# FFN entry: the second token tile of x is turned by VectorE block transposes and a DRAM round trip instead of TensorE transposes, with the entry matmuls reordered around it

A Trainium2 kernel in raw Bass, reviewed for correctness before it was run.

## The reference

~~~python
import math
import jax, jax.numpy as jnp
from jax import lax
import numpy as np
D_MODEL = 1024
BATCH = 1
SEQ = 256
DEPTH = 2
MIX_A = 512
SGU_GROUPS = 4
SGU_DG = MIX_A // SGU_GROUPS
CHUNK = 128
N_Q_HEADS = 8
N_KV_HEADS = 2
HEAD_DIM = 64
GQ = N_Q_HEADS // N_KV_HEADS
MIX_B = N_Q_HEADS * HEAD_DIM
MIX_WIDTH = MIX_A + MIX_B
WINDOW = 128
BLOCK = 128
N_BUCKETS = 32
MAX_DISTANCE = 128
D_FF = 2816
IN_COLS = 2 * MIX_A + MIX_B + 2 * N_KV_HEADS * HEAD_DIM
EPS = 1e-6
NEG_INF = -1e30
kernel_name = "hybrid_sgu_swa_macaron_encoder"
def _rmsnorm(x, g):
    x32 = x.astype(jnp.float32)
    inv = lax.rsqrt(jnp.mean(x32 * x32, axis=-1, keepdims=True) + EPS)
    return (x32 * inv).astype(x.dtype) * g
def _swiglu(h, w_in, w_out):
    gu = h @ w_in
    gate, up = jnp.split(gu, 2, axis=-1)
    return (jax.nn.silu(gate) * up) @ w_out
def _t5_bucket(rel):
    nb = N_BUCKETS // 2
    ret = (rel > 0).astype(np.int32) * nb
    n = np.abs(rel)
    max_exact = nb // 2
    large = max_exact + (np.log(np.maximum(n, 1).astype(np.float32) / max_exact)
                         / math.log(MAX_DISTANCE / max_exact) * (nb - max_exact)).astype(np.int32)
    large = np.minimum(large, nb - 1)
    return ret + np.where(n < max_exact, n, large).astype(np.int32)
def _spatial_gating(a_proj, norm_g, w_s, b_s):
    B, S, _ = a_proj.shape
    z = jax.nn.gelu(a_proj)
    u, v = jnp.split(z, 2, axis=-1)
    v = _rmsnorm(v.reshape(B, S, SGU_GROUPS, SGU_DG), norm_g.reshape(SGU_GROUPS, SGU_DG))
    vc = v.reshape(B, S // CHUNK, CHUNK, SGU_GROUPS, SGU_DG)
    s = jnp.einsum('gpq,bcqgd->bcpgd', w_s, vc) + b_s.T[:, :, None]
    return u * s.reshape(B, S, MIX_A)
def _windowed_gqa(q, k, v, q_g, k_g, sink, rel_bias):
    B, S, _ = q.shape
    nB = S // BLOCK
    q = _rmsnorm(q.reshape(B, S, N_Q_HEADS, HEAD_DIM), q_g)
    k = _rmsnorm(k.reshape(B, S, N_KV_HEADS, HEAD_DIM), k_g)
    v = v.reshape(B, S, N_KV_HEADS, HEAD_DIM)
    pad = ((0, 0), (BLOCK, BLOCK), (0, 0), (0, 0))
    kp = jnp.pad(k, pad).reshape(B, nB + 2, BLOCK, N_KV_HEADS, HEAD_DIM)
    vp = jnp.pad(v, pad).reshape(B, nB + 2, BLOCK, N_KV_HEADS, HEAD_DIM)
    kw = jnp.concatenate([kp[:, :-2], kp[:, 1:-1], kp[:, 2:]], axis=2)
    vw = jnp.concatenate([vp[:, :-2], vp[:, 1:-1], vp[:, 2:]], axis=2)
    qb = q.reshape(B, nB, BLOCK, N_KV_HEADS, GQ, HEAD_DIM)
    s = jnp.einsum('bnqhgd,bnkhd->bnhgqk', qb, kw).astype(jnp.float32) * (HEAD_DIM ** -0.5)
    rel = np.arange(3 * BLOCK)[None, :] - BLOCK - np.arange(BLOCK)[:, None]
    bias = rel_bias[_t5_bucket(rel)]
    bias = jnp.transpose(bias, (2, 0, 1)).reshape(N_KV_HEADS, GQ, BLOCK, 3 * BLOCK).astype(jnp.float32)
    key_pos = np.arange(nB)[:, None] * BLOCK + np.arange(3 * BLOCK)[None, :] - BLOCK
    valid = (np.abs(rel) <= WINDOW)[None] & ((key_pos >= 0) & (key_pos < S))[:, None, :]
    s = jnp.where(jnp.asarray(valid)[None, :, None, None], s + bias, NEG_INF)
    sink_l = sink.astype(jnp.float32).reshape(N_KV_HEADS, GQ)[None, None, :, :, None, None]
    m = jnp.maximum(jnp.max(s, axis=-1, keepdims=True), sink_l)
    p = jnp.exp(s - m)
    p = p / (jnp.sum(p, axis=-1, keepdims=True) + jnp.exp(sink_l - m))
    o = jnp.einsum('bnhgqk,bnkhd->bnqhgd', p.astype(vw.dtype), vw)
    return o.reshape(B, S, MIX_B)
def setup_inputs(seed: int = 0) -> dict:
    key = jax.random.key(seed)
    ks = jax.random.split(key, 20)
    f = jnp.float32
    nrm = lambda k, shape, scale: jax.random.normal(k, shape, f) * scale
    gain = lambda k, shape: 1.0 + 0.05 * jax.random.normal(k, shape, f)
    return {
        "x": jax.random.normal(ks[0], (BATCH, SEQ, D_MODEL), f),
        "ffn1_norm": gain(ks[1], (DEPTH, D_MODEL)),
        "ffn1_w_in": nrm(ks[2], (DEPTH, D_MODEL, 2 * D_FF), D_MODEL ** -0.5),
        "ffn1_w_out": nrm(ks[3], (DEPTH, D_FF, D_MODEL), D_FF ** -0.5),
        "mix_norm": gain(ks[4], (DEPTH, D_MODEL)),
        "w_mix_in": nrm(ks[5], (DEPTH, D_MODEL, IN_COLS), D_MODEL ** -0.5),
        "sgu_norm": gain(ks[6], (DEPTH, MIX_A)),
        "sgu_w": nrm(ks[7], (DEPTH, SGU_GROUPS, CHUNK, CHUNK), 0.5 * CHUNK ** -0.5),
        "sgu_b": gain(ks[8], (DEPTH, SGU_GROUPS, CHUNK)),
        "q_norm": gain(ks[9], (DEPTH, HEAD_DIM)),
        "k_norm": gain(ks[10], (DEPTH, HEAD_DIM)),
        "sink": nrm(ks[11], (DEPTH, N_Q_HEADS), 0.5),
        "rel_bias": nrm(ks[12], (N_BUCKETS, N_Q_HEADS), 0.5),
        "w_mix_out": nrm(ks[13], (DEPTH, MIX_WIDTH, D_MODEL), MIX_WIDTH ** -0.5),
        "ffn2_norm": gain(ks[14], (DEPTH, D_MODEL)),
        "ffn2_w_in": nrm(ks[15], (DEPTH, D_MODEL, 2 * D_FF), D_MODEL ** -0.5),
        "ffn2_w_out": nrm(ks[16], (DEPTH, D_FF, D_MODEL), D_FF ** -0.5),
    }
def reference(x, ffn1_norm, ffn1_w_in, ffn1_w_out, mix_norm, w_mix_in, sgu_norm, sgu_w, sgu_b,
              q_norm, k_norm, sink, rel_bias, w_mix_out, ffn2_norm, ffn2_w_in, ffn2_w_out):
    for l in range(DEPTH):
        x = x + 0.5 * _swiglu(_rmsnorm(x, ffn1_norm[l]), ffn1_w_in[l], ffn1_w_out[l])
        h = _rmsnorm(x, mix_norm[l])
        p = h @ w_mix_in[l]
        a_proj = p[..., :2 * MIX_A]
        q = p[..., 2 * MIX_A:2 * MIX_A + MIX_B]
        kv_w = N_KV_HEADS * HEAD_DIM
        k = p[..., 2 * MIX_A + MIX_B:2 * MIX_A + MIX_B + kv_w]
        v = p[..., 2 * MIX_A + MIX_B + kv_w:]
        out_a = _spatial_gating(a_proj, sgu_norm[l], sgu_w[l], sgu_b[l])
        out_b = _windowed_gqa(q, k, v, q_norm[l], k_norm[l], sink[l], rel_bias)
        x = x + jnp.concatenate([out_a, out_b], axis=-1) @ w_mix_out[l]
        x = x + 0.5 * _swiglu(_rmsnorm(x, ffn2_norm[l]), ffn2_w_in[l], ffn2_w_out[l])
    return x
_drawn_inputs = setup_inputs
def setup_inputs(seed=0):
    import zlib
    import numpy as np
    out = dict(_drawn_inputs(seed))
    spreads = {}
    factors = {'sgu_norm': 3.929, 'q_norm': 8.0, 'k_norm': 8.0, 'sink': 8.0}
    for name, (base, spread) in spreads.items():
        noise = np.random.default_rng([zlib.crc32(name.encode()), seed]).standard_normal(out[name].shape)
        drawn = base * np.exp(spread * noise) if base else spread * noise
        out[name] = __import__('jax').numpy.asarray(drawn.astype(out[name].dtype))
    for name, factor in factors.items():
        out[name] = (out[name] * factor).astype(out[name].dtype)
    return out
~~~

## The kernel before

This version passed the check below.

Parts that the change does not touch are left out, as marked.

~~~python
from contextlib import ExitStack
import numpy as np
import concourse.bass as bass
from concourse import mybir
F32 = mybir.dt.float32
F32R = mybir.dt.float32r
BF16 = mybir.dt.bfloat16
ACT = mybir.ActivationFunctionType
ALU = mybir.AluOpType
AX_X = mybir.AxisListType.X
P = 128
EPS = 1e-6
NEG_INF = -1e30
WINDOW = 128
N_BUCKETS = 32
MAX_DISTANCE = 128
SLOTS = 6
RAW = 3
UNIT = 2048
FC = 256
LAYER_POS = 78
EMPTY = 44
BIAS_AFTER = 10
LAYER_UNITS = LAYER_POS - 1
FFN_BASE = (0, 45)
POS_KV, POS_Q, POS_V, POS_U, POS_OUT = 33, 34, 36, 38, 40
OUT_TILES = (4, 6, 0, 2)
RAW_UNITS = tuple(len([p for p in range(LAYER_POS) if p % RAW == r and p != EMPTY]) for r in range(RAW))
# ... lines 29 to 34 left out
def bucket_of(rel):
# ... lines 36 to 40 left out
    return (rel > 0).astype(np.int32) * nb + np.where(n < exact, n, np.minimum(large, nb - 1))
def by_tokens(v):
    return v.rearrange("p k (i n) -> p k i n", n=32)
def by_channel(v):
    return v.rearrange("p (i k n) -> p k i n", i=4, n=32)
def h_as_loaded(v, kk):
# ... lines 47 to 54 left out
FILLS = ["k0", "k1", "q0", "q1", "p0a", "p0b", "p1a", "p1b", "p2a", "p2b", "p3a", "p3b"]
ROW_HALVES = (slice(0, 64), slice(64, 128))
BY_ACT = [n for n in FILLS if not n.endswith("b")]
BY_DVE = [n for n in FILLS if n.endswith("b") or n[0] in "kq"]
PROJ = ["KV", "Q", "V", "U"]
TAKEN = ["KV0", "KV1", "Q0", "Q1", "V0", "V1", "U0", "U1"]
NORMED = ["K0", "K1", "Q0", "Q1", "V0", "V1"]
def encoder(nc, x, ffn1_norm, ffn1_w_in, ffn1_w_out, mix_norm, w_mix_in, sgu_norm, sgu_w, sgu_b,
            q_norm, k_norm, sink, rel_bias, w_mix_out, ffn2_norm, ffn2_w_in, ffn2_w_out, out):
    _, S, D = x.shape
    DEPTH = ffn1_w_in.shape[0]
    DFF = ffn1_w_out.shape[1]
    NCH = DFF // FC
    MIX_A = sgu_norm.shape[1]
    NG = sgu_w.shape[1]
    HD = q_norm.shape[1]
    NH = sink.shape[1]
    KT = D // P
    assert S == 2 * P and NCH == 11 and D == 1024 and MIX_A == 512 and NH == 8 and HD == 64 and NG == 4
    w_in = [w.rearrange("l (k p) n -> l p k n", p=P) for w in (ffn1_w_in, ffn2_w_in)]
    w_out = [w.rearrange("l (k p) n -> l p k n", p=P) for w in (ffn1_w_out, ffn2_w_out)]
    mix_in = w_mix_in.rearrange("l (k p) n -> l p k n", p=P)
    mix_out = w_mix_out.rearrange("l (k p) n -> l p k n", p=P)
    x_tiles = x.rearrange("b (t p) d -> (b t) p d", p=P)
    out_tiles = out.rearrange("b (t p) d -> (b t) p d", p=P)
    RELS = 2 * S - 1
    COPIES = 16
    h_rows = nc.dram_tensor("h_rows", (P, 2 * FC), F32, kind="Internal").ap()
    a_rows = nc.dram_tensor("a_rows", (DEPTH, 2, P, MIX_A), F32, kind="Internal").ap()
    bias_rows = nc.dram_tensor("bias_rows", (NH, COPIES, RELS), F32, kind="Internal").ap()
    with ExitStack() as ctx:
        def sb(name, shape, dt=F32):
            return ctx.enter_context(nc.sbuf_tensor(name, shape, dt))
        def bank(name):
            return ctx.enter_context(nc.psum_tensor(name, [P, 512], F32))
        def sem(name):
            return ctx.enter_context(nc.semaphore(name))
# ... lines 92 to 96 left out
        xT_hi, xT_lo = xT[:, :, 0, :], xT[:, :, 1, :]
        hT_hi = sb("hT_hi", [P, 2, 2, S], F32R)
        hT_lo = sb("hT_lo", [P, 2, 2, S], F32R)
        small = sb("small", [P, 4, FC])
        gate, h = small[:, 0:2, :], small[:, 2:4, :]
        pT = small[:, :, :].rearrange("p (a b) n -> p a (b n)", a=2)
        p_all = pT.rearrange("p a (c n) -> p (a c) n", n=P)
        p_halves = [p_all[:, :, rows_] for rows_ in ROW_HALVES]
        sc = sb("sc", [P, 2, 4, S])
        xg = sc[:, 0, :, :].rearrange("p (a b) n -> p a (b n)", a=2)
        bias = sb("bias", [P, NH, 3 * P])
        qs = sb("qs", [P, 2, MIX_A])
        kv = sb("kv", [P, 2, 4 * HD])
        kd = sb("kd", [P, 2, 2, P])
        qT_hi = sb("qT_hi", [P, 2, 4, P], F32R)
        kT_hi = sb("kT_hi", [P, 2, S], F32R)
        qT_lo = hT_lo[:, :, :, :].rearrange("p t a (b n) -> p t (a b) n", n=P)
        kT_lo = hT_hi[:, 0, :, :].rearrange("p t (g n) -> p t g n", n=P)
        gv = sb("gv", [P, 2, MIX_A])
# ... lines 116 to 122 left out
        NROW = 60
# ... lines 124 to 126 left out
        G_Q, G_K, G_B = 3 * KT, 3 * KT + 1, 3 * KT + 2
# ... lines 128 to 142 left out
        U = [bank("U0"), bank("U1")]
        TR = [bank("TR0"), bank("TR1")]
        GU = (U, TR)
        acc = [[bank("C0"), bank("C1")], [bank("D0"), bank("D1")]]
        C0, C1 = acc[0]
        PROJ_BANK = {"KV0": U[0], "KV1": U[1], "Q0": C0, "Q1": C1, "V0": U[0], "V1": U[1],
                     "U0": acc[1][0], "U1": U[0]}
        PV, SG = acc[1][1], U[1]
        HT = {0: [C1, acc[1][1]], 10: TR}
# ... lines 152 to 176 left out
        hT_psum = sem("hT_psum")
        hT_hi_done = sem("hT_hi_done")
        hT_lo_done = sem("hT_lo_done")
        acc_ready = sem("acc_ready")
        half_sum = sem("half_sum")
        quarter_sum = sem("quarter_sum")
        part_added = sem("part_added")
        x_new = sem("x_new")
        xT_psum = sem("xT_psum")
        xg_done = sem("xg_done")
        xT_hi_done = sem("xT_hi_done")
        xT_lo_done = sem("xT_lo_done")
        ms_done = sem("ms_done")
        inv_done = sem("inv_done")
        proj_ready = sem("proj_ready")
        proj_taken = sem("proj_taken")
        sq_done = sem("sq_done")
        sums_done = sem("sums_done")
        rstd_done = sem("rstd_done")
# ... lines 196 to 237 left out
            return L * (4 * NCH) + j * 4 + (2 * NCH * f + 2 * c + t + 1)
        def n_gu(L, f, c, j=0):
            return L * (2 * NCH) + j * 2 + (NCH * f + c + 1)
        def n_turned(L, f, c, j=0):
            return L * (2 * (NCH - 2)) + j * 2 + ((NCH - 2) * f + c)
        def n_hT(L, f, c, t):
            return L * 8 + (4 * f + (2 if c == 10 else 0) + t + 1)
        def n_tran(L, q, t, half):
            return L * 12 + (4 * q + 2 * t + half + 1)
        def n_x_new(L, ph, t, half):
            return L * 12 + (4 * (ph + 1) + 2 * t + half + 1)
        def n_inv(L, q, t):
            return L * 6 + (2 * q + t + 1)
        def n_of(L, names, name):
            return L * len(names) + (names.index(name) + 1)
        block = ctx.enter_context(nc.Block())
        @block.sync
        def _(sp):
            def load(L, p, parts, j=0):
                sp.wait_ge(lo_ready, n_raw_free(L, p, j))
                sp.sem_inc(turns_sp, 1)
                dst = raw[:, p % RAW, :]
                for d, s in parts(dst):
                    sp.dma_start(d, s).then_inc(unit_loaded[p % RAW], 16)
            def load_in(L, f, c, u, j=0):
                def parts(dst):
# ... lines 264 to 268 left out
            def load_first(L, u, parts=(0, 1)):
                if 0 in parts:
                    sp.wait_ge(lo_ready, n_raw_free(L, u))
                    sp.sem_inc(turns_sp, 1)
                d = raw[:, u, :].rearrange("p (k g n) -> p k g n", k=4, g=2)
# ... lines 274 to 297 left out
            def store_a(L, t):
                sp.wait_ge(a_turned, L * 2 + (t + 1))
                sp.dma_start(a_rows[L, t], qs[:, t, :]).then_inc(a_stored, 16)
            def load_a(L, t):
                sp.wait_ge(a_stored, L * 32 + 16 * (t + 1))
                for j in range(4):
                    src = bass.AP(a_rows.tensor, (2 * L + t) * P * MIX_A + j * P,
# ... lines 305 to 307 left out
            def store_h(L, f, c, j=0):
                sp.wait_ge(h_turned, n_turned(L, f, c, j))
                sp.dma_start(h_rows, h_turns).then_inc(h_stored, 16)
            def load_h(L, f, c, j=0):
                sp.wait_ge(h_stored, 16 * n_turned(L, f, c, j))
                for g in range(4):
                    src = bass.AP(h_rows.tensor, g * P, [[2 * FC, 32], [32 * 2 * FC, 4], [1, P]])
                    sp.dma_start(h_cols[32 * g:32 * g + 32, :].rearrange("p (i n) -> p i n", i=4), src
                                 ).then_inc(h_loaded, 16)
            def ffn_weights(L, f, after):
                def chunk(c, j=0):
                    load_in(L, f, c + 1, 0, j)
                    load_in(L, f, c + 1, 1, j)
                    if c >= 2:
                        store_h(L, f, c - 1, j)
                        load_h(L, f, c - 1, j)
                    load_out(L, f, c, j)
                chunk(0)
                chunk(1)
                if L == 0 and f == 0:
                    load_in(L, f, 3, 0)
                    store_h(L, f, 1)
                    load_in(L, f, 3, 1)
                    load_h(L, f, 1)
                    load_out(L, f, 2)
                    chunk(3)
                    with sp.Fori(0, 3) as j:
                        chunk(4, j)
# ... lines 336 to 344 left out
                load_h(L, f, 9)
            sp.dma_start(xs[:, 0, :], x_tiles[0]).then_inc(x_loaded[0], 16)
            load_first(0, 0)
            load_first(0, 1, (0,))
            sp.dma_start(xs[:, 1, :], x_tiles[1]).then_inc(x_loaded[1], 16)
            load_first(0, 1, (1,))
            for L in range(DEPTH):
# ... lines 352 to 367 left out
            for t, half in ((0, 0), (0, 1), (1, 0)):
                sp.wait_ge(x_new, n_x_new(DEPTH - 1, 2, t, half))
                cols = slice(half * 512, (half + 1) * 512)
                sp.dma_start(out_tiles[t][:, cols], xs[:, t, cols]).then_inc(stored, 16)
            sp.wait_ge(x_new, n_x_new(DEPTH - 1, 2, 1, 1))
            sp.dma_start(out_tiles[1][:, 512:768], xs[:, 1, 512:768]).then_inc(stored, 16)
            sp.wait_ge(stored, 80)
        @block.gpsimd
        def _(pool):
# ... lines 377 to 421 left out
            for L in range(DEPTH):
# ... lines 423 to 427 left out
                pool.dma_start(sgain[:, :], sgu_norm[bass.ds(L, 1), :].partition_broadcast(P)[:, 0, :]).then_inc(mix_params, 16)
                pool.dma_start(sinks[:, :], sink[bass.ds(L, 1), :].partition_broadcast(P)[:, 0, :]).then_inc(mix_params, 16)
                inverse_rms(L, 1, 0)
                inverse_rms(L, 1, 1)
# ... lines 432 to 443 left out
        def _(act):
            def split(L, p, j=0):
                act.wait_ge(unit_loaded[p % RAW], n_loaded(L, p, j))
                act.wait_ge(units_used, n_slot_free(L, p, j))
                act.activation(w_hi[:, p % SLOTS, :], raw[:, p % RAW, :], ACT.Copy).then_inc(hi_ready, 1)
            def split_first(L, p):
                act.wait_ge(first_loaded[p], 32 * (L + 1))
                act.wait_ge(units_used, n_slot_free(L, p))
                act.activation(w_hi[:, p, 0:UNIT // 2], raw[:, p, 0:UNIT // 2], ACT.Copy).then_inc(half_hi, 1)
            def split_rest(L, p):
                act.wait_ge(unit_loaded[p], n_loaded(L, p))
                act.activation(w_hi[:, p, UNIT // 2:], raw[:, p, UNIT // 2:], ACT.Copy).then_inc(hi_ready, 1)
            def silu(L, f, c, t, j=0):
                if t == 0:
                    act.wait_ge(gu_ready, n_gu(L, f, c, j))
# ... lines 459 to 463 left out
            def take_hT(L, f, c, t):
                act.wait_ge(hT_psum, n_hT(L, f, c, t))
                act.activation(hT_hi[:, 0, :, t * P:(t + 1) * P],
                               HT[c][t][:, 0:FC].rearrange("p (k n) -> p k n", k=2), ACT.Copy).then_inc(hT_hi_done, 1)
            def round_h(L, f, c, j=0):
                act.wait_ge(h_loaded, 64 * n_turned(L, f, c, j))
                for kk in range(2):
                    act.activation(h_as_tokens(hT_hi[:, c % 2, kk, :]), h_as_loaded(h_cols, kk), ACT.Copy
                                   ).then_inc(hT_hi_done, 1)
            def sum_squares(L, ph, t):
                if ph < 0:
                    act.wait_ge(x_loaded[t], 16)
                else:
                    act.wait_ge(x_new, n_x_new(L, ph, t, 1))
                if ph >= 0 or t == 1:
                    act.wait_ge(ms_done, n_inv(L, ph + 1, t) - 1)
                act.activation(sq[:, :].bitcast(BF16), xs[:, t, :], ACT.Square, accum_out=ms[:, t:t + 1]).then_inc(ms_done, 1)
            def take_xT(L, q, t, halves=(0, 1)):
                for half in halves:
                    act.wait_ge(xg_done, n_tran(L, q, t, half))
                    act.activation(xT_hi[:, 4 * half:4 * half + 4, t * P:(t + 1) * P],
                                   xg[:, half, :].rearrange("p (k n) -> p k n", k=4), ACT.Copy).then_inc(xT_hi_done, 1)
            def ffn(L, f, after):
                def chunk(c, j=0):
                    split(L, pos_in(f, c + 1, 0), j)
                    if c >= 2:
                        round_h(L, f, c - 1, j)
                    split(L, pos_in(f, c + 1, 1), j)
                    silu(L, f, c, 0, j)
                    silu(L, f, c, 1, j)
                    split(L, pos_out(f, c), j)
                split(L, pos_in(f, 1, 0))
                silu(L, f, 0, 0)
                if L == 0 and f == 0:
                    sum_squares(0, -1, 1)
                    silu(L, f, 0, 1)
                    split(L, pos_in(f, 1, 1))
                else:
                    split(L, pos_in(f, 1, 1))
                    silu(L, f, 0, 1)
                split(L, pos_out(f, 0))
                take_hT(L, f, 0, 0)
                take_hT(L, f, 0, 1)
                chunk(1)
                with act.Fori(0, 4) as j:
                    chunk(2, j)
                    chunk(3, j)
                split(L, pos_out(f, 10))
                round_h(L, f, 9)
# ... lines 513 to 526 left out
                if after is None and L == DEPTH - 1:
                    act.wait_ge(x_new, n_x_new(L, 2, 1, 1) + 1)
                    act.dma_start(out_tiles[1][:, 768:1024], xs[:, 1, 768:1024]).then_inc(stored, 16)
                    return
                sum_squares(L, 2 * f, 0)
                if after is None:
                    if L < DEPTH - 1:
                        take_xT(L, 3, 0)
                else:
                    take_xT(L, 1, 0)
                    split(L, after[2])
                sum_squares(L, 2 * f, 1)
            def take(L, name, dst, func, width):
                t = int(name[-1])
                if t == 0:
                    act.wait_ge(proj_ready, n_of(L, PROJ, name[:-1]))
                else:
                    last = {"KV": POS_KV, "Q": POS_Q + 1, "V": POS_V + 1, "U": POS_U + 1}[name[:-1]]
                    act.wait_ge(units_used, n_used(L, last))
                if name[:-1] == "KV":
                    act.wait_ge(inv_done, n_inv(L, 1, t))
# ... lines 548 to 560 left out
            def evacuate(L, name, dst, width=512, scale=1.0):
# ... lines 562 to 564 left out
                if len(dst.shape) == 3:
                    src = src.rearrange("p (k n) -> p k n", k=dst.shape[1])
                act.activation(dst, src, ACT.Copy, scale=scale).then_inc(tr_act, 1)
            def take_o(L, t):
                act.wait_ge(pv_ready, L * 4 + (2 * t + 2))
                act.activation(xT_hi[:, 4:8, t * P:(t + 1) * P], PV[:, :].rearrange("p (k n) -> p k n", k=4),
                               ACT.Copy).then_inc(o_hi_done, 1)
            def take_a(L, t):
                act.wait_ge(a_loaded[t], (L + 1) * 64)
                act.activation(by_tokens(xT_hi[:, 0:4, t * P:(t + 1) * P]), by_channel(gv[:, t, :]),
                               ACT.Copy).then_inc(a_hi_done, 1)
            def exps(L, r):
                t, half = divmod(r, 2)
# ... lines 578 to 583 left out
                act.activation(esink[:, c:c + 4], sd[:, c:c + 4], ACT.Exp).then_inc(probs_ready, 1)
            act.dma_start(rows[0:2 * KT, :], ffn1_norm.rearrange("l (k p) -> (l k) p", p=P)).then_inc(gain_loaded, 16)
            take_xT(0, 0, 0, (0,))
            split_first(0, 0)
            take_xT(0, 0, 0, (1,))
            split_rest(0, 0)
            split_first(0, 1)
            sum_squares(0, -1, 0)
            for L in range(DEPTH):
                take_xT(L, 0, 1)
                if L == 0:
                    split_rest(0, 1)
                ffn(L, 0, [POS_KV, POS_Q, POS_Q + 1])
                take_xT(L, 1, 1)
                take(L, "KV0", kv[:, 0, :], ACT.Copy, 4 * HD)
                take_squares(L, "K0", 2 * HD)
                split(L, POS_V)
                split(L, POS_V + 1)
                take(L, "KV1", kv[:, 1, :], ACT.Copy, 4 * HD)
                take_squares(L, "K1", 2 * HD)
                split(L, POS_U)
# ... lines 605 to 630 left out
                take_o(L, 1)
                split(L, POS_OUT + 2)
                split(L, POS_OUT + 3)
                take_a(L, 0)
                split(L, FFN_BASE[1])
                take_a(L, 1)
                split(L, FFN_BASE[1] + 1)
                sum_squares(L, 1, 0)
                take_xT(L, 2, 0)
                sum_squares(L, 1, 1)
                take_xT(L, 2, 1)
                ffn(L, 1, None)
        @block.vector
        def _(dve):
            steps = 0
            def step(ins):
                nonlocal steps
                steps += 1
                ins.then_inc(dve_step, 1)
                dve.wait_ge(dve_step, steps)
            def split(L, p, j=0):
                dve.wait_ge(hi_ready, n_unit(L, p, j))
                dve.tensor_tensor(w_lo[:, p % SLOTS, :], raw[:, p % RAW, :], w_hi[:, p % SLOTS, :].bitcast(F32),
                                  ALU.subtract).then_inc(lo_ready, 1)
            def split_first(L, p):
                dve.wait_ge(half_hi, L * 2 + (p + 1))
                dve.tensor_tensor(w_lo[:, p, 0:UNIT // 2], raw[:, p, 0:UNIT // 2], w_hi[:, p, 0:UNIT // 2].bitcast(F32),
                                  ALU.subtract).then_inc(half_lo, 1)
            def split_rest(L, p):
                dve.wait_ge(hi_ready, n_unit(L, p))
                dve.tensor_tensor(w_lo[:, p, UNIT // 2:], raw[:, p, UNIT // 2:], w_hi[:, p, UNIT // 2:].bitcast(F32),
                                  ALU.subtract).then_inc(lo_ready, 1)
            def multiply(L, f, c, t, j=0):
                dve.wait_ge(silu_done, n_ffn(L, f, c, t, j))
                up, silu_ = GU[c % 2][t][:, FC:2 * FC], gate[:, t, :]
# ... lines 666 to 679 left out
            def rest_h(L, f, c, j=0):
                for kk in range(2):
                    dve.wait_ge(hT_hi_done, n_ffn(L, f, c, kk, j))
                    dve.tensor_tensor(h_as_tokens(hT_lo[:, c % 2, kk, :]), h_as_loaded(h_cols, kk),
                                      h_as_tokens(hT_hi[:, c % 2, kk, :]).bitcast(F32), ALU.subtract).then_inc(hT_lo_done, 1)
            def take_hT(L, f, c, t):
                dve.wait_ge(hT_hi_done, n_ffn(L, f, c, t))
                cols = slice(t * P, (t + 1) * P)
                dve.tensor_tensor(hT_lo[:, 0, :, cols], HT[c][t][:, 0:FC].rearrange("p (k n) -> p k n", k=2),
                                  hT_hi[:, 0, :, cols].bitcast(F32), ALU.subtract).then_inc(hT_lo_done, 1)
            def residual(L, ph, t):
                if t == 0:
                    dve.wait_ge(acc_ready, L * 3 + (ph + 1))
                elif ph == 1:
                    dve.wait_ge(units_used, n_used(L, POS_OUT + 3))
                else:
                    if ph == 2 and L == DEPTH - 1:
                        dve.wait_ge(units_used, n_used(L, pos_out(1, 9)))
                        xq = xs[:, 1, 768:1024]
                        dve.scalar_tensor_tensor(out=xq, in0=acc[1][1][:, 256:512], scalar=inv[:, 1:2], in1=xq,
                                                 op0=ALU.mult, op1=ALU.add).then_inc(part_added, 1)
                        dve.wait_ge(part_added, 1)
                    dve.wait_ge(half_sum, L * 2 + (ph // 2 + 1))
                for half in range(2):
                    if t == 1 and half == 1 and ph == 2 and L == DEPTH - 1:
                        for q in range(2):
# ... lines 706 to 710 left out
                            dve.scalar_tensor_tensor(out=xq, in0=(acc[1][1], U[0])[q][:, 0:256],
                                                     scalar=inv[:, 1:2], in1=xq,
                                                     op0=ALU.mult, op1=ALU.add).then_inc(x_new, 1)
                        return
                    if t == 1 and half == 1 and ph != 1:
                        dve.wait_ge(units_used, n_used(L, pos_out(ph // 2, 10)))
                        dve.sem_inc(turns_dve, 1)
                    xh = xs[:, t, half * 512:(half + 1) * 512]
                    dve.scalar_tensor_tensor(out=xh, in0=acc[t][half][:, :], scalar=1.0 if ph == 1 else inv[:, t:t + 1], in1=xh,
                                             op0=ALU.mult, op1=ALU.add).then_inc(x_new, 1)
            def take_xg(L, q, t, half):
                g0 = {0: 2 * KT, 1: 0, 2: KT, 3: 2 * KT}[q]
                dve.wait_ge(xT_psum, n_tran(L, q, t, half))
                if t == 1:
                    dve.wait_ge(xT_lo_done, n_tran(L, q, 0, half))
                gain = gcur[:, g0 + 4 * half:g0 + 4 * half + 4].unsqueeze(2).to_broadcast([P, 4, P])
                dve.tensor_tensor(xg[:, half, :].rearrange("p (k n) -> p k n", k=4),
                                  TR[half][:, :].rearrange("p (k n) -> p k n", k=4), gain, ALU.mult).then_inc(xg_done, 1)
            def take_xT_lo(L, q, t, half):
                dve.wait_ge(xT_hi_done, n_tran(L, q, t, half))
                ks, cols = slice(4 * half, 4 * half + 4), slice(t * P, (t + 1) * P)
                dve.tensor_tensor(xT_lo[:, ks, cols], xg[:, half, :].rearrange("p (k n) -> p k n", k=4),
                                  xT_hi[:, ks, cols].bitcast(F32), ALU.subtract).then_inc(xT_lo_done, 1)
            def take_xT(L, q, t):
                for half in range(2):
                    take_xg(L, q, t, half)
# ... lines 737 to 744 left out
            def ffn(L, f, after):
# ... lines 746 to 750 left out
                        dve.wait_ge(rows_T, 2)
                        step(dve.tensor_copy(gall[:, 2 * KT:NROW], C0[:, 2 * KT:NROW]))
                        dve.sem_inc(gain_taken, 1)
                    split(L, pos_in(f, c + 1, 1), j)
                    multiply(L, f, c, 0, j)
                    multiply(L, f, c, 1, j)
                    turn_h(L, f, c, j)
                    split(L, pos_out(f, c), j)
                split(L, pos_in(f, 1, 0))
                multiply(L, f, 0, 0)
                if L == 0 and f == 0:
                    multiply(L, f, 0, 1)
                    split(L, pos_in(f, 1, 1))
                else:
                    split(L, pos_in(f, 1, 1))
                    multiply(L, f, 0, 1)
                split(L, pos_out(f, 0))
                take_hT(L, f, 0, 0)
                take_hT(L, f, 0, 1)
                chunk(1)
                with dve.Fori(0, 4) as j:
                    chunk(2, j)
                    chunk(3, j)
                if f == 0:
                    layer_gains(L)
# ... lines 776 to 811 left out
            def scale_q(L, t):
                dve.wait_ge(rstd_done, n_of(L, NORMED, f"Q{t}"))
                qv = qs[:, t, :].rearrange("p (h d) -> p h d", h=NH)
                dve.tensor_tensor(qv, qv, rstd[:, 4 + 8 * t:12 + 8 * t].unsqueeze(2).to_broadcast([P, NH, HD]),
                                  ALU.mult).then_inc(q_normed, 1)
            def scale_v(L, t):
                dve.wait_ge(rstd_done, n_of(L, NORMED, f"V{t}"))
# ... lines 819 to 861 left out
            def take_o_lo(L, t):
                dve.wait_ge(o_hi_done, L * 2 + (t + 1))
                cols = slice(t * P, (t + 1) * P)
                dve.tensor_tensor(xT_lo[:, 4:8, cols], PV[:, :].rearrange("p (k n) -> p k n", k=4),
                                  xT_hi[:, 4:8, cols].bitcast(F32), ALU.subtract).then_inc(o_lo_done, 1)
            def gated(L, t):
                dve.wait_ge(sg_ready, L * 2 + (t + 1))
# ... lines 869 to 879 left out
            def take_a_lo(L, t):
                dve.wait_ge(a_hi_done, L * 2 + (t + 1))
                cols = slice(t * P, (t + 1) * P)
                dve.tensor_tensor(by_tokens(xT_lo[:, 0:4, cols]), by_channel(gv[:, t, :]),
                                  by_tokens(xT_hi[:, 0:4, cols]).bitcast(F32), ALU.subtract).then_inc(a_lo_done, 1)
            dve.sem_inc(x_new, 4)
            dve.memset(mx[:, :], 0.0).then_inc(units_used, SLOTS)
# ... lines 887 to 890 left out
            dve.sem_inc(gain_taken, 1)
            for half in range(2):
                take_xg(0, 0, 0, half)
            take_xT_lo(0, 0, 0, 0)
            split_first(0, 0)
            split_rest(0, 0)
            take_xT_lo(0, 0, 0, 1)
            split_first(0, 1)
            for L in range(DEPTH):
                take_xT(L, 0, 1)
                if L == 0:
                    split_rest(0, 1)
                ffn(L, 0, [POS_KV, POS_Q, POS_Q + 1])
                take_xT(L, 1, 1)
                sum_of(L, "K0", 0, 2, HD)
                scale_k(L, 0)
                split(L, POS_V)
                sum_of(L, "K1", 2, 2, HD)
                scale_k(L, 1)
                sum_of(L, "Q0", 4, NH, HD)
                evacuate_lo(L, "k0", kT_lo[:, 0, :, :], kT_hi[:, :, 0:P], gcur[:, G_K:G_K + 1])
# ... lines 912 to 947 left out
                split(L, POS_OUT + 2)
                split(L, POS_OUT + 3)
                take_a_lo(L, 0)
                split(L, FFN_BASE[1])
                take_a_lo(L, 1)
                residual(L, 1, 0)
                split(L, FFN_BASE[1] + 1)
                take_xT(L, 2, 0)
                residual(L, 1, 1)
                take_xT(L, 2, 1)
                ffn(L, 1, None)
        @block.tensor
        def _(pe):
            def split_ready(L, p, j=0):
                pe.wait_ge(lo_ready, L * LAYER_UNITS + j * 6 + (RAW + nth(p) + 1))
            def products(outs, x_hi, x_lo, slot, cols, start, stop, reopened=False):
                for out_, c in zip(outs, cols):
                    pe.matmul(out_, x_hi, w_hi[:, slot, c], start=start, stop=False, skip_group_check=reopened)
                    pe.matmul(out_, x_hi, w_lo[:, slot, c], start=False, stop=False, skip_group_check=reopened)
# ... lines 967 to 993 left out
            def transpose_x(L, q, t):
                for half in range(2):
                    for i in range(4):
                        k = 4 * half + i
                        last = pe.transpose(TR[half][:, i * P:(i + 1) * P], xs[:, t, k * P:(k + 1) * P], ident[:, :])
                    last.then_inc(xT_psum, 1)
            def enter_first():
                def product(t, k, w_of):
                    kk = k % 4
                    return pe.matmul(U[t][:, :], xT_hi[:, k, t * P:(t + 1) * P], w_of[:, k // 4, kk * 512:(kk + 1) * 512],
                                     start=k == 0 and w_of is w_hi, stop=False)
                def high_high(t, ks):
                    for k in ks:
                        product(t, k, w_hi)
                def high_low(t, ks):
                    for k in ks:
                        last = product(t, k, w_lo)
# ... lines 1011 to 1034 left out
                high_high(0, (4, 5))
                pe.wait_ge(xT_lo_done, n_tran(0, 0, 0, 1))
                low_high(0, (4, 5))
                pe.wait_ge(half_lo, 2)
                high_low(0, (4, 5))
                for u in range(2):
                    ks = range(4 * u, 4 * u + 4)
                    pe.wait_ge(xT_hi_done, n_tran(0, 0, 1, u))
                    high_high(1, ks)
                    high_low(1, ks)
                    pe.wait_ge(xT_lo_done, n_tran(0, 0, 1, u))
                    low_high(1, ks, True).then_inc(units_used, 1)
                    if u == 0:
                        pe.wait_ge(hi_ready, n_unit(0, 1))
# ... lines 1049 to 1052 left out
            def last_columns():
                L, slot = DEPTH - 1, pos_out(1, 10) % SLOTS
                for q, to in enumerate((acc[1][1][:, 0:256], U[0][:, 0:256])):
                    if q == 0:
                        pe.wait_ge(part_added, 1)
                    for kk in range(2):
# ... lines 1059 to 1062 left out
                        last = pe.matmul(to, h_lo, w_hi[:, slot, c], start=False, stop=kk == 1, skip_group_check=q == 0)
                    last.then_inc(quarter_sum if q == 0 else units_used, 1)
            def ffn(L, f):
                def enter(c, t, u, j=0):
                    last = project(L, pos_in(f, c, u), t, u, GU[c % 2][t][:, :], 2 * FC, j)
                    if t == 0 and u == 1:
                        last.then_inc(gu_ready, 1)
                def enter_entry(t, u):
                    pe.wait_ge(xT_lo_done, n_tran(L, 2 * f, t, u))
                    enter(0, t, u)
                def transpose_h(c, t):
# ... lines 1074 to 1077 left out
                def leave(c, t, j=0, stop=False):
                    pe.wait_ge(hT_lo_done, n_ffn(L, f, c, t if c in (0, 10) else 1, j))
                    cols = slice(t * P, (t + 1) * P)
                    last = sum_out(L, pos_out(f, c), t, lambda kk: hT_hi[:, c % 2, kk, cols],
                                   lambda kk: hT_lo[:, c % 2, kk, cols], c == 0, stop or c == 10, j)
                    if t == 0 and c == 10:
                        last.then_inc(acc_ready, 1)
                def chunk(c, j=0):
                    for u in range(2):
                        for t in range(2):
                            if c >= 2 and u == 0:
                                pe.wait_ge(h_done, n_ffn(L, f, c - 2, t, j))
                            if L == 0 and f == 0 and c == 1 and u == 1 and t == 1:
                                other_rows()
                            enter(c, t, u, j)
                        if c == 1 and u == 0:
                            transpose_h(0, 0)
                            transpose_h(0, 1)
                    if L == 0 and f == 0 and c == 1:
                        pe.wait_ge(gain_taken, 2)
                    leave(c - 1, 0, j)
                    leave(c - 1, 1, j)
                if L == 0 and f == 0:
                    enter_first()
                else:
                    enter_entry(0, 0)
                    pe.wait_ge(x_new, n_x_new(L, 2 * f - 1, 1, 1))
                    pe.wait_ge(xg_done, n_tran(L, 2 * f, 0, 1))
                    transpose_x(L, 2 * f, 1)
                    enter_entry(0, 1)
                    enter_entry(1, 0)
                    enter_entry(1, 1)
                chunk(1)
                with pe.Fori(0, 4) as j:
                    chunk(2, j)
                    chunk(3, j)
                pe.wait_ge(h_done, n_ffn(L, f, 8, 1))
                enter(10, 0, 0)
                enter(10, 0, 1)
                enter(10, 1, 0)
# ... lines 1118 to 1122 left out
                leave(9, 1, 0, f == 1 and L == DEPTH - 1)
                pe.wait_ge(x_new, n_x_new(L, 2 * f, 0, 1))
                pe.wait_ge(hT_lo_done, n_ffn(L, f, 10, 1))
                if f == 1:
# ... lines 1127 to 1131 left out
                for n in range(2):
# ... lines 1133 to 1135 left out
                    for kk in range(2):
                        last = products([acc[1][n][:, :]], hT_hi[:, 0, kk, P:2 * P], hT_lo[:, 0, kk, P:2 * P],
                                        pos_out(f, 10) % SLOTS, [slice(kk * D + n * 512, kk * D + (n + 1) * 512)],
                                        False, kk == 1, f == 1 and L == DEPTH - 1)
                    last.then_inc(half_sum if n == 0 else units_used, 1)
            def fill(L, name, blocks):
                n = FILLS.index(name)
                if n >= 2:
                    before = FILLS[n - 2]
                    if before in BY_DVE:
                        pe.wait_ge(tr_dve, n_of(L, BY_DVE, before))
                    else:
                        pe.wait_ge(tr_act, n_of(L, BY_ACT, before))
                else:
                    pe.wait_ge(xg_done, n_tran(L, 1, 1, n))
                for i, b in enumerate(blocks):
                    last = pe.transpose(TR[n % 2][:, i * P:(i + 1) * P], b, ident[:, :])
# ... lines 1153 to 1291 left out
_INS = ["x", "ffn1_norm", "ffn1_w_in", "ffn1_w_out", "mix_norm", "w_mix_in", "sgu_norm", "sgu_w", "sgu_b",
        "q_norm", "k_norm", "sink", "rel_bias", "w_mix_out", "ffn2_norm", "ffn2_w_in", "ffn2_w_out"]
def kernel(**inputs):
# ... lines 1295 to 1300 left out
    for name in _INS:
        a = _np.ascontiguousarray(inputs[name])
        arrays[f"in_{name}_dram"] = a
        args.append(nc.dram_tensor(f"in_{name}_dram", a.shape, _mybir.dt.from_np(a.dtype), kind="ExternalInput").ap())
    args.append(nc.dram_tensor("out_0_dram", arrays["in_x_dram"].shape, _mybir.dt.float32, kind="ExternalOutput").ap())
# ... lines 1306 to 1309 left out
~~~

## The change

At every FFN entry except the very first, the second token tile of x no longer goes through TensorE transposes and PSUM. VectorE transposes 32x32 blocks into `x_turns` right after each half of the residual, and SP stores them to `x_rows` and reloads them with channels on the partitions into `xg`. VectorE then applies the norm gain, and ScalarE and VectorE split the result into `xT_hi` and `xT_lo`. TensorE fills the wait with the chunk-1 products of tile 0, so its time goes to matmuls.

~~~diff
--- before.py
+++ after.py
@@ -78,8 +78,9 @@
     x_tiles = x.rearrange("b (t p) d -> (b t) p d", p=P)
     out_tiles = out.rearrange("b (t p) d -> (b t) p d", p=P)
     RELS = 2 * S - 1
     COPIES = 16
+    x_rows = nc.dram_tensor("x_rows", (2, P, D // 2), F32, kind="Internal").ap()
     h_rows = nc.dram_tensor("h_rows", (P, 2 * FC), F32, kind="Internal").ap()
     a_rows = nc.dram_tensor("a_rows", (DEPTH, 2, P, MIX_A), F32, kind="Internal").ap()
     bias_rows = nc.dram_tensor("bias_rows", (NH, COPIES, RELS), F32, kind="Internal").ap()
     with ExitStack() as ctx:
@@ -102,9 +103,9 @@
         pT = small[:, :, :].rearrange("p (a b) n -> p a (b n)", a=2)
         p_all = pT.rearrange("p a (c n) -> p (a c) n", n=P)
         p_halves = [p_all[:, :, rows_] for rows_ in ROW_HALVES]
         sc = sb("sc", [P, 2, 4, S])
-        xg = sc[:, 0, :, :].rearrange("p (a b) n -> p a (b n)", a=2)
+        xg, x_turns = [sc[:, i, :, :].rearrange("p (a b) n -> p a (b n)", a=2) for i in range(2)]
         bias = sb("bias", [P, NH, 3 * P])
         qs = sb("qs", [P, 2, MIX_A])
         kv = sb("kv", [P, 2, 4 * HD])
         kd = sb("kd", [P, 2, 2, P])
@@ -182,8 +183,11 @@
         quarter_sum = sem("quarter_sum")
         part_added = sem("part_added")
         x_new = sem("x_new")
         xT_psum = sem("xT_psum")
+        x_turned = sem("x_turned")
+        x_stored = [sem("x_stored0"), sem("x_stored1")]
+        x_back = [sem("x_back0"), sem("x_back1")]
         xg_done = sem("xg_done")
         xT_hi_done = sem("xT_hi_done")
         xT_lo_done = sem("xT_lo_done")
         ms_done = sem("ms_done")
@@ -243,8 +247,13 @@
         def n_hT(L, f, c, t):
             return L * 8 + (4 * f + (2 if c == 10 else 0) + t + 1)
         def n_tran(L, q, t, half):
             return L * 12 + (4 * q + 2 * t + half + 1)
+        def n_xT_psum(L, q, t, half):
+            before = {(0, 0): 0, (0, 1): 4, (0, 2): 8, (0, 3): 10, (1, 1): 12, (1, 2): 16}
+            return before[L, q] + 2 * t + half + 1
+        def n_trip(L, f):
+            return 2 * L + f - 1
         def n_x_new(L, ph, t, half):
             return L * 12 + (4 * (ph + 1) + 2 * t + half + 1)
         def n_inv(L, q, t):
             return L * 6 + (2 * q + t + 1)
@@ -313,8 +322,18 @@
                 for g in range(4):
                     src = bass.AP(h_rows.tensor, g * P, [[2 * FC, 32], [32 * 2 * FC, 4], [1, P]])
                     sp.dma_start(h_cols[32 * g:32 * g + 32, :].rearrange("p (i n) -> p i n", i=4), src
                                  ).then_inc(h_loaded, 16)
+            def trip_of_x(n):
+                for half in range(2):
+                    sp.wait_ge(x_turned, 2 * n + half + 1)
+                    sp.dma_start(x_rows[half], x_turns[:, half, :]).then_inc(x_stored[half], 16)
+                for half in range(2):
+                    sp.wait_ge(x_stored[half], 16 * (n + 1))
+                    for g in range(4):
+                        src = bass.AP(x_rows.tensor, half * P * 512 + g * P, [[512, 32], [32 * 512, 4], [1, P]])
+                        sp.dma_start(xg[32 * g:32 * g + 32, half, :].rearrange("p (i n) -> p i n", i=4), src
+                                     ).then_inc(x_back[half], 16)
             def ffn_weights(L, f, after):
                 def chunk(c, j=0):
                     load_in(L, f, c + 1, 0, j)
                     load_in(L, f, c + 1, 1, j)
@@ -322,8 +341,10 @@
                         store_h(L, f, c - 1, j)
                         load_h(L, f, c - 1, j)
                     load_out(L, f, c, j)
                 chunk(0)
+                if L > 0 or f > 0:
+                    trip_of_x(n_trip(L, f))
                 chunk(1)
                 if L == 0 and f == 0:
                     load_in(L, f, 3, 0)
                     store_h(L, f, 1)
@@ -477,8 +498,14 @@
                     act.wait_ge(x_new, n_x_new(L, ph, t, 1))
                 if ph >= 0 or t == 1:
                     act.wait_ge(ms_done, n_inv(L, ph + 1, t) - 1)
                 act.activation(sq[:, :].bitcast(BF16), xs[:, t, :], ACT.Square, accum_out=ms[:, t:t + 1]).then_inc(ms_done, 1)
+            def take_xT_back(L, q):
+                for half in range(2):
+                    act.wait_ge(xg_done, n_tran(L, q, 1, half))
+                    ks = slice(4 * half, 4 * half + 4)
+                    act.activation(by_tokens(xT_hi[:, ks, P:2 * P]), by_channel(xg[:, half, :]), ACT.Copy
+                                   ).then_inc(xT_hi_done, 1)
             def take_xT(L, q, t, halves=(0, 1)):
                 for half in halves:
                     act.wait_ge(xg_done, n_tran(L, q, t, half))
                     act.activation(xT_hi[:, 4 * half:4 * half + 4, t * P:(t + 1) * P],
@@ -492,15 +519,21 @@
                     silu(L, f, c, 0, j)
                     silu(L, f, c, 1, j)
                     split(L, pos_out(f, c), j)
                 split(L, pos_in(f, 1, 0))
-                silu(L, f, 0, 0)
                 if L == 0 and f == 0:
+                    silu(L, f, 0, 0)
                     sum_squares(0, -1, 1)
                     silu(L, f, 0, 1)
                     split(L, pos_in(f, 1, 1))
                 else:
+                    if f == 1:
+                        sum_squares(L, 1, 1)
+                    else:
+                        sum_squares(L - 1, 2, 1)
                     split(L, pos_in(f, 1, 1))
+                    silu(L, f, 0, 0)
+                    take_xT_back(L, 2 * f)
                     silu(L, f, 0, 1)
                 split(L, pos_out(f, 0))
                 take_hT(L, f, 0, 0)
                 take_hT(L, f, 0, 1)
@@ -534,9 +567,10 @@
                         take_xT(L, 3, 0)
                 else:
                     take_xT(L, 1, 0)
                     split(L, after[2])
-                sum_squares(L, 2 * f, 1)
+                if after is not None:
+                    sum_squares(L, 2 * f, 1)
             def take(L, name, dst, func, width):
                 t = int(name[-1])
                 if t == 0:
                     act.wait_ge(proj_ready, n_of(L, PROJ, name[:-1]))
@@ -589,10 +623,10 @@
             split_rest(0, 0)
             split_first(0, 1)
             sum_squares(0, -1, 0)
             for L in range(DEPTH):
-                take_xT(L, 0, 1)
                 if L == 0:
+                    take_xT(0, 0, 1)
                     split_rest(0, 1)
                 ffn(L, 0, [POS_KV, POS_Q, POS_Q + 1])
                 take_xT(L, 1, 1)
                 take(L, "KV0", kv[:, 0, :], ACT.Copy, 4 * HD)
@@ -636,10 +670,8 @@
                 take_a(L, 1)
                 split(L, FFN_BASE[1] + 1)
                 sum_squares(L, 1, 0)
                 take_xT(L, 2, 0)
-                sum_squares(L, 1, 1)
-                take_xT(L, 2, 1)
                 ffn(L, 1, None)
         @block.vector
         def _(dve):
             steps = 0
@@ -717,11 +749,27 @@
                         dve.sem_inc(turns_dve, 1)
                     xh = xs[:, t, half * 512:(half + 1) * 512]
                     dve.scalar_tensor_tensor(out=xh, in0=acc[t][half][:, :], scalar=1.0 if ph == 1 else inv[:, t:t + 1], in1=xh,
                                              op0=ALU.mult, op1=ALU.add).then_inc(x_new, 1)
+                    if t == 1 and (ph == 1 or (ph == 2 and L < DEPTH - 1)):
+                        dve.wait_ge(x_new, n_x_new(L, ph, 1, half))
+                        dve.transpose(x_turns[:, half, :].rearrange("p (g k n) -> p g k n", g=4, k=4),
+                                      xh.rearrange("p (k g n) -> p g k n", g=4, k=4)).then_inc(x_turned, 1)
+            def take_xT_back(L, q):
+                g0 = {0: 2 * KT, 2: KT}[q]
+                for half in range(2):
+                    dve.wait_ge(x_back[half], 64 * (n_trip(L, q // 2) + 1))
+                    blocks = xg[:, half, :].rearrange("p (i k n) -> p i k n", i=4, k=4)
+                    gain = gcur[:, g0 + 4 * half:g0 + 4 * half + 4].unsqueeze(1).unsqueeze(3).to_broadcast([P, 4, 4, 32])
+                    dve.tensor_tensor(blocks, blocks, gain, ALU.mult).then_inc(xg_done, 1)
+                for half in range(2):
+                    dve.wait_ge(xT_hi_done, n_tran(L, q, 1, half))
+                    ks = slice(4 * half, 4 * half + 4)
+                    dve.tensor_tensor(by_tokens(xT_lo[:, ks, P:2 * P]), by_channel(xg[:, half, :]),
+                                      by_tokens(xT_hi[:, ks, P:2 * P]).bitcast(F32), ALU.subtract).then_inc(xT_lo_done, 1)
             def take_xg(L, q, t, half):
                 g0 = {0: 2 * KT, 1: 0, 2: KT, 3: 2 * KT}[q]
-                dve.wait_ge(xT_psum, n_tran(L, q, t, half))
+                dve.wait_ge(xT_psum, n_xT_psum(L, q, t, half))
                 if t == 1:
                     dve.wait_ge(xT_lo_done, n_tran(L, q, 0, half))
                 gain = gcur[:, g0 + 4 * half:g0 + 4 * half + 4].unsqueeze(2).to_broadcast([P, 4, P])
                 dve.tensor_tensor(xg[:, half, :].rearrange("p (k n) -> p k n", k=4),
@@ -756,14 +804,16 @@
                     multiply(L, f, c, 1, j)
                     turn_h(L, f, c, j)
                     split(L, pos_out(f, c), j)
                 split(L, pos_in(f, 1, 0))
-                multiply(L, f, 0, 0)
                 if L == 0 and f == 0:
+                    multiply(L, f, 0, 0)
                     multiply(L, f, 0, 1)
                     split(L, pos_in(f, 1, 1))
                 else:
                     split(L, pos_in(f, 1, 1))
+                    take_xT_back(L, 2 * f)
+                    multiply(L, f, 0, 0)
                     multiply(L, f, 0, 1)
                 split(L, pos_out(f, 0))
                 take_hT(L, f, 0, 0)
                 take_hT(L, f, 0, 1)
@@ -896,10 +946,10 @@
             split_rest(0, 0)
             take_xT_lo(0, 0, 0, 1)
             split_first(0, 1)
             for L in range(DEPTH):
-                take_xT(L, 0, 1)
                 if L == 0:
+                    take_xT(0, 0, 1)
                     split_rest(0, 1)
                 ffn(L, 0, [POS_KV, POS_Q, POS_Q + 1])
                 take_xT(L, 1, 1)
                 sum_of(L, "K0", 0, 2, HD)
@@ -953,9 +1003,8 @@
                 residual(L, 1, 0)
                 split(L, FFN_BASE[1] + 1)
                 take_xT(L, 2, 0)
                 residual(L, 1, 1)
-                take_xT(L, 2, 1)
                 ffn(L, 1, None)
         @block.tensor
         def _(pe):
             def split_ready(L, p, j=0):
@@ -1084,8 +1133,10 @@
                         last.then_inc(acc_ready, 1)
                 def chunk(c, j=0):
                     for u in range(2):
                         for t in range(2):
+                            if c == 1 and t == 0 and (L > 0 or f > 0):
+                                continue
                             if c >= 2 and u == 0:
                                 pe.wait_ge(h_done, n_ffn(L, f, c - 2, t, j))
                             if L == 0 and f == 0 and c == 1 and u == 1 and t == 1:
                                 other_rows()
@@ -1100,12 +1151,11 @@
                 if L == 0 and f == 0:
                     enter_first()
                 else:
                     enter_entry(0, 0)
-                    pe.wait_ge(x_new, n_x_new(L, 2 * f - 1, 1, 1))
-                    pe.wait_ge(xg_done, n_tran(L, 2 * f, 0, 1))
-                    transpose_x(L, 2 * f, 1)
                     enter_entry(0, 1)
+                    enter(1, 0, 0)
+                    enter(1, 0, 1)
                     enter_entry(1, 0)
                     enter_entry(1, 1)
                 chunk(1)
                 with pe.Fori(0, 4) as j:
~~~

## The check

The check is the build for the chip, then a run in the instruction-level simulator with its race detector on. The run must end, and the outputs must be finite and agree with the reference within bounds. The ways it can end:

A. it passes
B. a data race: two accesses to the same memory (SBUF, PSUM or DRAM) that nothing orders, a PSUM bank conflict among them
C. a semaphore race: a wait that different increments can meet, or an increment or clear that is not ordered with a wait and can change what the wait sees
D. deadlock or hang: instructions wait on each other for ever, whether the build finds the cycle, the simulator stops, or the run times out
E. NaN or inf turns up in an output or on the way
F. wrong values: finite, but they differ from the reference by more than the check allows
G. a read of memory that was never written or still holds another tile's data, or an access out of bounds
H. the build refuses the kernel: no space, an operand or instruction that the hardware rules do not allow, or a check of the builder such as low-precision accumulation
I. the chip stops the program with an error

## The review, before the run

**Layout.** The transpose gives `x_turns[32i+p, g*128+k*32+n] = x[32i+n, k*128+32g+p]`. The reload source starts at `half * P * 512 + g * P` with `[[512, 32], [32 * 512, 4], [1, P]]`. It therefore puts `x[32i+n, k*128+q]` at `xg[q, (i k n)]`, where q = 32g+p. `by_channel` reads this as p k i n, and `by_tokens` writes token 32i+n. The gain broadcast `[P, 4, 4, 32]` varies only along k, matching the `(i k n)` blocks. This is correct, and each operand has three free dims, like those in `take_a_lo`.

**New semaphores.** `n_trip` gives 0, 1, 2 for (0,1), (1,0), (1,1).
- Each trip adds 2 to `x_turned`, 16 to each `x_stored`, and 4×16 = 64 to each `x_back`. The waits are 2n+half+1, 16(n+1) and 64(n+1).
- The next trip's stores follow `x_turned`, which VectorE raises only after waiting for the previous `x_back`. `x_rows` and `x_turns` are therefore free, and no partial counts mix.

**`xT_psum`.** The increments are 4 for (0,0), 4 for (0,1), 2 for (0,2), 2 for (0,3), 4 for (1,1), 2 for (1,2). The running bases 0, 4, 8, 10, 12, 16 match `before`. `xg_done`, `xT_hi_done` and `xT_lo_done` still get two per tile in the same order, so `n_tran` holds.

**`x_new` in the residual.** For L=0, ph=1, t=1, half=0 the wait is 11: 4 initial, 4 from ph 0, 2 from t=0, 1 own. It orders the transpose after its own input.

**`xg` reuse by DMA.** For q=2, VectorE runs `take_xT(L, 2, 0)` before `residual(L, 1, 1)`. The former waits for ScalarE's read through `xT_hi_done`. The `x_turned` increment therefore follows both readers, given in-order completion on one engine. The kernel relies on this elsewhere, as with `last.then_inc(xT_psum, 1)` after four transposes. For L=1, f=0 the same order is needed inside the unshown end of `ffn`, and ScalarE's sequence there suggests it.

**`x_turns` is `sc[:, 1]`.** The attention readers finish before `residual(L, 1, 1)`, which waits on `n_used(L, POS_OUT + 3)`. Later attention writes follow `x_back`. Another alias of this half in unshown lines is the remaining question.

**`xT` tile 1 overwritten.** The out-projection reads end at `POS_OUT + 3`, and FFN2 reads end before `pos_out(1, 10)`. Both precede `x_turned`, hence `xg_done`.

**PSUM.** `enter(1, 0, u)` writes TR[0]. It comes after `enter_entry(0, 1)`, whose `xT_lo_done` wait implies both gain reads of TR are done. The dropped PE wait on `x_new` also protected `acc[1]`. Now `lo_ready` for the chunk-1 units, and `xT_lo_done` for tile 1, follow `residual(..., 1)` and its own `x_new` wait. `transpose_h(0, 1)` into `acc[1][1]` is therefore still ordered.

**Counts in PE.** `gu_ready` rises for c=0 and then c=1. `units_used` should rise on tile 1, still in position order. The `continue` in `chunk(1)` skips exactly the two calls moved earlier, and `transpose_h` still runs after the t loop.

**Deadlock.**
- SP reaches the trip after loading unit 49, whose raw slot needs only the split of 46, done before `residual(L, 1, 1)`.
- ScalarE does split 47, squares, split 48, `silu(0,0)`, `take_xT_back`, `silu(0,1)`.
- VectorE does splits 47 and 48, `take_xT_back`, multiplies.
- PE gives `gu_ready` for chunk 0 before needing 47 or 48. `silu(0,0)` needs only tile 0.
- For L=1, f=0, unit 4 needs the split of unit 1, which stood before `take_xT(1, 0, 1)` in the old order. No cycle results.

**Norm statistics.** `sum_squares(L, 1, 1)` and `sum_squares(L - 1, 2, 1)` moved, but `ms_done` order is unchanged and none is lost or doubled. Gains for (1,0) sit in `gcur` from 2*KT until `layer_gains(1)`, which runs later.

**Numerics.** The transposes only move fp32 data, and the same gain and split follow.

**Least trusted.** The `sc` reuse: `xg` as a DMA target right after tile 0, and `x_turns` against unshown aliases.

A 81%, B 8%, C 2%, D 3%, E 0.5%, F 2%, G 1%, H 2%, I 0.5%

Forecast: A

## The result

The version passed the check. It also gave the right result on a Trainium2 chip.

## An earlier try

An earlier version of this change failed with a data race:

~~~text
PsumBankConflict: PSUM bank conflict (core 0): PE WRITE(TR0) and the earlier DVE READ(TR0) both use PSUM bank 2, partitions 0-31, and nothing orders them: the earlier instruction is DVE instruction #259 and engine PE is only synchronized with DVE instructions through #257. Two engines may not access one 2048-byte PSUM bank within the same 32-partition quadrant at the same time, reads included and whether or not their bytes overlap (here partitions 0-127 on DVE and 0-127 on PE): the bank is one single-ported RAM per partition and the hardware does not arbitrate. On trn2 the NEFF runs to completion and NRT reports TRAINIUM_NC_ERROR_TYPE_PSUM_COLLISION (NRT_EXEC_COMPLETED_WITH_ERR, code 1004), a colliding read can return corrupted data and a colliding Activation or DVE write is mostly dropped; measured for every pairing of a PE write, an Activation read or write and a DVE read or write in one block, clean across quadrants and across banks. Order the two with a semaphore wait, or put them on different banks. (neuron-cc's scheduler fences such pairs, in a pass concourse does not run; Tile serializes the accesses to each PSUM bank.)
[cut]
~~~

From that version to this one:

~~~diff
--- before.py
+++ after.py
@@ -243,23 +243,22 @@
         def n_gu(L, f, c, j=0):
             return L * (2 * NCH) + j * 2 + (NCH * f + c + 1)
         def n_turned(L, f, c, j=0):
             return L * (2 * (NCH - 2)) + j * 2 + ((NCH - 2) * f + c)
         def n_hT(L, f, c, t):
             return L * 8 + (4 * f + (2 if c == 10 else 0) + t + 1)
         def n_tran(L, q, t, half):
             return L * 12 + (4 * q + 2 * t + half + 1)
         def n_xT_psum(L, q, t, half):
-            if L == 0 and q < 2:
-                return 4 * q + 2 * t + half + 1
-            return n_trip(L, q) * 2 + (6 if n_trip(L, q) < 3 else 8) + half + 1 + (2 * t if q == 1 else 0)
-        def n_trip(L, q):
-            return 2 * L + q - 2
+            before = {(0, 0): 0, (0, 1): 4, (0, 2): 8, (0, 3): 10, (1, 1): 12, (1, 2): 16}
+            return before[L, q] + 2 * t + half + 1
+        def n_trip(L, f):
+            return 2 * L + f - 1
         def n_x_new(L, ph, t, half):
             return L * 12 + (4 * (ph + 1) + 2 * t + half + 1)
         def n_inv(L, q, t):
             return L * 6 + (2 * q + t + 1)
         def n_of(L, names, name):
             return L * len(names) + (names.index(name) + 1)
         block = ctx.enter_context(nc.Block())
         @block.sync
         def _(sp):
@@ -338,19 +337,19 @@
                 def chunk(c, j=0):
                     load_in(L, f, c + 1, 0, j)
                     load_in(L, f, c + 1, 1, j)
                     if c >= 2:
                         store_h(L, f, c - 1, j)
                         load_h(L, f, c - 1, j)
                     load_out(L, f, c, j)
                 chunk(0)
                 if L > 0 or f > 0:
-                    trip_of_x(n_trip(*((L, 2) if f == 1 else (L - 1, 3))))
+                    trip_of_x(n_trip(L, f))
                 chunk(1)
                 if L == 0 and f == 0:
                     load_in(L, f, 3, 0)
                     store_h(L, f, 1)
                     load_in(L, f, 3, 1)
                     load_h(L, f, 1)
                     load_out(L, f, 2)
                     chunk(3)
                     with sp.Fori(0, 3) as j:
@@ -752,19 +751,19 @@
                     dve.scalar_tensor_tensor(out=xh, in0=acc[t][half][:, :], scalar=1.0 if ph == 1 else inv[:, t:t + 1], in1=xh,
                                              op0=ALU.mult, op1=ALU.add).then_inc(x_new, 1)
                     if t == 1 and (ph == 1 or (ph == 2 and L < DEPTH - 1)):
                         dve.wait_ge(x_new, n_x_new(L, ph, 1, half))
                         dve.transpose(x_turns[:, half, :].rearrange("p (g k n) -> p g k n", g=4, k=4),
                                       xh.rearrange("p (k g n) -> p g k n", g=4, k=4)).then_inc(x_turned, 1)
             def take_xT_back(L, q):
                 g0 = {0: 2 * KT, 2: KT}[q]
                 for half in range(2):
-                    dve.wait_ge(x_back[half], 64 * (n_trip(L, q) + 1))
+                    dve.wait_ge(x_back[half], 64 * (n_trip(L, q // 2) + 1))
                     blocks = xg[:, half, :].rearrange("p (i k n) -> p i k n", i=4, k=4)
                     gain = gcur[:, g0 + 4 * half:g0 + 4 * half + 4].unsqueeze(1).unsqueeze(3).to_broadcast([P, 4, 4, 32])
                     dve.tensor_tensor(blocks, blocks, gain, ALU.mult).then_inc(xg_done, 1)
                 for half in range(2):
                     dve.wait_ge(xT_hi_done, n_tran(L, q, 1, half))
                     ks = slice(4 * half, 4 * half + 4)
                     dve.tensor_tensor(by_tokens(xT_lo[:, ks, P:2 * P]), by_channel(xg[:, half, :]),
                                       by_tokens(xT_hi[:, ks, P:2 * P]).bitcast(F32), ALU.subtract).then_inc(xT_lo_done, 1)
             def take_xg(L, q, t, half):
~~~

## Which parts matter

Each of these was run through the same check:

- the change without its part at lines 721 to 766 (from `def take_xg(L, q, t, half):`) of the kernel before: deadlocked ("DeadlockException: Deadlock detected! / simulate(): machine quiescent with 19 timeline(s) still parked — deadlock: /   core 0 I-1116: parked on SemWait { wait: SyncWait { sync_type: semaphore, id: 146, ant_name: Some("ms_done"), wait_mode: sem_ge_imm, wait_value: Some(7), wait_reg: None }, receive_overhead_ns: 8 }")

## Why

**Counts of `xT_psum`.** After the change, PE transposes tile 1 only for the first FFN entry and the mix entries. The increments are therefore 4 for (0,0), 4 for (0,1), 2 for (0,2), 2 for (0,3), 4 for (1,1) and 2 for (1,2). The table `before` holds the running sums 0, 4, 8, 10, 12, 16, so `dve.wait_ge(xT_psum, n_xT_psum(L, q, t, half))` can be met only by the transposes it names.

The earlier try shows what a slip here does. Its formula gave 7 and 8 for (0,2), where 9 and 10 are right. It gave 9 and 10 for (0,3), where 11 and 12 are right. For (1,1) it gave 9 to 12 against 13 to 16, and for (1,2) it gave 11 and 12 against 17 and 18.

The (0,1) transposes already bring the count to 8. DVE's `take_xg` for (0,2) could therefore read TR before PE had written it. That fits the report of a PE write to TR0 against an earlier DVE read that nothing orders. The report names neither the call nor the loop trip.

**Counts of `x_back`.** The same step of the repair changed a second number. With the old `n_trip(L, q)`, VectorE at L = 1, f = 0 got 2 + 0 - 2 = 0 and waited for 64, which trip 0 had already supplied. It could have scaled `xg` before the reload landed. The present `n_trip(L, q // 2)` gives 1 and waits for 128. This slip was not run by itself.

**The round trip.**
- VectorE waits on its own `x_new` before each transpose, so the block transpose reads finished data. The Trainium skill, "VectorE: DVE Perf Modes", reports that a same-engine read directly after a write, with no semaphore between the two, came back stale.
- Each half has its own `x_stored`, and four reloads of 16 each make the 64 that VectorE waits for. The Trainium skill, "DMA: Bandwidth & Descriptors", warns that transfers in flight on a shared semaphore can satisfy a wait for only one of them. Here the wait covers all four reloads, and VectorE waits for them before it can start another trip.
- VectorE scales `xg` in place. It reads `xg` again only after `xT_hi_done`, which ScalarE raises after `xg_done`.

**PSUM.** `enter(1, 0, 0)` writes TR[0] after `enter_entry(0, 1)`. That call's `xT_lo_done` wait lies behind the tile-0 gain reads of both TR banks. PE's old wait on `x_new` is gone, but `xT_lo_done` for tile 1 follows the residual reads of `acc[1]` in VectorE order.

**The part left out.** The omitted lines contain the VectorE call `take_xT_back(L, 2 * f)` and the wait on `n_xT_psum`. The range starts where the change inserts the block transposes into `x_turns`, so these appear to be left out too; SP's wait on `x_turned` in `trip_of_x` would then not be met either.
- ScalarE keeps its own `take_xT_back`, which waits for `xg_done` at `n_tran(0, 2, 1, 0)` = 11. The count stops at 4 + 4 + 2 = 10.
- ScalarE has already run `silu(0,0)` and stands before `silu(0,1)`. VectorE's `multiply(0,1)` needs that `silu(0,1)`.
- By the code, six squares have been issued by then. The seventh, `sum_squares(0, 2, 0)`, comes later in ScalarE's order. The printed waiter on `ms_done` at 7 is thus downstream, and by the code what holds that count back is ScalarE's wait on `xg_done`.

That run shows the part is needed, but not that the new `xT_psum` wait alone is. By arithmetic, `n_tran` would ask for 13 and 14 at (0,3), while PE has raised only 12 by then. This was not run.

**Not settled.** The pass shows no conflict over `sc[:, 1]`, but the lines that could alias it are not printed. The saving in time is not shown either.

## On a chip

The version gave the right result on a Trainium2 chip, so here the simulator's pass was borne out. The Trainium skill's page "PSUM — Partial Sum Buffer" says a bank collision is not arbitrated and that colliding reads can be wrong even without the error being raised, so the safety of the TR banks rests on the semaphore order in the code and not on that run's timing. How other timings would behave is not shown.

## The review in hindsight

The forecast was right. The deciding step was the recount of `xT_psum`: the review listed the increments for each transpose phase, formed the sums 0, 4, 8, 10, 12, 16 and compared them with `before`. The earlier try had exactly that kind of number wrong, and its reported conflict fits it. The review also computed `n_trip` as 0, 1, 2 and checked `x_back` against 64(n+1), which covers the second number that the repair changed.

Its deadlock walk placed ScalarE's `take_xT_back` between `silu(0,0)` and `silu(0,1)`. With the VectorE call left out, the same walk explains the hang.

The place it trusted least, the reuse of `sc`, held. It marked the aliasing there as open because the lines are not printed, which was fair. No real flaw stands out.

## What to carry to other kernels

When a change removes some increments of a cumulative semaphore, list every remaining increment in program order and recompute each wait value. In the earlier try of this kernel, the transpose waits were too low, starting by two at (0,2), and the run failed with a PSUM bank conflict. Evaluate each index helper with every argument set that its callers pass, since two engines may call it in different conventions. When work moves from one engine to another, check that each producer call still has its consumer call: without the VectorE half the kernel deadlocked, and the waiter printed was not the one holding up the rest.
